# A change to a kernel

A Trainium2 kernel in raw Bass. Each change is traced through the code before it is run; then its result is given, and at the end why.

## The inputs

From the reference program:

~~~python
D_MODEL = 1024
BATCH = 1
SEQ = 256
DEPTH = 1
N_MIXERS = 2
MLSTM_HEADS = 4
MLSTM_DK = 128
MLSTM_DV = D_MODEL // MLSTM_HEADS
MLSTM_CHUNK = 128
QK_WIDTH = MLSTM_HEADS * MLSTM_DK
V_WIDTH = MLSTM_HEADS * MLSTM_DV
N_GATE_COLS = 4 * MLSTM_HEADS
MLSTM_IN_WIDTH = 2 * QK_WIDTH + 2 * V_WIDTH + N_GATE_COLS
FORGET_BIAS = 3.0
POOL_WINDOWS = (2, 4, 8, 16)
POOL_GROUPS = len(POOL_WINDOWS)
POOL_GROUP_WIDTH = D_MODEL // POOL_GROUPS
D_FF = 4 * D_MODEL
PLE_DIM = 256
N_MLSTM_LAYERS = (DEPTH + N_MIXERS - 1) // N_MIXERS
N_POOL_LAYERS = DEPTH // N_MIXERS
EPS = 1e-6
CHUNK = 64
Q_BLOCK = 128
FOX_HEADS = 8
FOX_HEAD_DIM = 64
FOX_WIDTH = FOX_HEADS * FOX_HEAD_DIM
RWKV_HEADS = 8
RWKV_HEAD_DIM = 64
RWKV_WIDTH = RWKV_HEADS * RWKV_HEAD_DIM
W_LORA = 64
A_LORA = 64
G_LORA = 128
GN_EPS = 64e-5
PEER_HEADS = 8
PEER_N_KEYS = 128
PEER_N_EXPERTS = PEER_N_KEYS * PEER_N_KEYS
PEER_HALF = 128
PEER_TOPK = 16
PEER_TOKEN_BLOCK = 128
DN_ALPHA = (2 * DEPTH) ** 0.25
LN_EPS = 1e-5
def setup_inputs(seed=0):
    out = dict(first_inputs(seed))
    for name, value in second_inputs(seed + 1).items():
        if name != "x":
            out[name + "_2"] = value
    return out
def setup_inputs(seed=0):
    import zlib
    import numpy as np
    out = dict(_drawn_inputs(seed))
    spreads = {}
    factors = {'norm_ple': 5.877,
     'ple_gate_b': 26.945,
     'fox_f_bias_2': 38.144,
     'rwkv_w2_2': 8.0,
     'rwkv_k_k_2': 37.732,
     'rwkv_k_a_2': 3.901,
     'rwkv_ln_g_2': 4.872,
     'rwkv_ln_b_2': 33.527,
     'ln1_b_2': 3.963,
     'ln2_b_2': 5.682}
    for name, (base, spread) in spreads.items():
        noise = np.random.default_rng([zlib.crc32(name.encode()), seed]).standard_normal(out[name].shape)
        drawn = base * np.exp(spread * noise) if base else spread * noise
        out[name] = __import__('jax').numpy.asarray(drawn.astype(out[name].dtype))
    for name, factor in factors.items():
        out[name] = (out[name] * factor).astype(out[name].dtype)
    return out
~~~

## The kernel

This version passes the check below. Parts that the changes do not touch are left out, as marked.

~~~python
from contextlib import ExitStack
import concourse.bass as bass
from concourse import mybir
ALU = mybir.AluOpType
ACT = mybir.ActivationFunctionType
F32 = mybir.dt.float32
F32R = mybir.dt.float32r
BF16 = mybir.dt.bfloat16
U32 = mybir.dt.uint32
AX_X = mybir.AxisListType.X
P = 128
S = 256
NT = S // P
D = 1024
# ... lines 15 to 17 left out
GN_EPS = 64e-5
# ... lines 19 to 21 left out
RH, RN = 8, 64
CH_T = 64
NCH = S // CH_T
NPAIR = RH // 2
RW_CHUNKS = (3 * RH * RN + 64 + 64 + 128) // P
DECAY = 0.6065306597126334
NEG = -1.0e30
BLK = 16
PH, NK, TOPK = 8, 128, 16
# ... lines 31 to 36 left out
FIRST = {}
_at = 0
for _name, _n in COUNTS:
    FIRST[_name] = _at
    _at += _n
N_ITEMS = _at
RING = 4
# ... lines 44 to 52 left out
INVERSE = [
# ... lines 54 to 63 left out
def evacuated(upto, adds):
    return sum(r[3] == adds for r in INVERSE[:upto + 1])
def bass_blocks(nc, weights, x_in, p_in, vec_in, rows_in, gate_w_in, lora_in, mb_in, fb_in, out):
    with ExitStack() as ctx:
        base = 16512
        slab = ctx.enter_context(nc.sbuf_tensor("slab", [P, 53208], F32))
        def at(name, shape, dt, offset):
            return nc.alloc_sbuf_tensor_at(name, shape, dt, offset=base + offset)
# ... lines 72 to 75 left out
        WH = at("WH", [P, RING, D], F32R, 40960)
        WL = at("WL", [P, RING, D], F32R, 57344)
# ... lines 78 to 80 left out
        ident = at("ident", [P, P], F32, C0 + 1024)
# ... lines 82 to 88 left out
        eps_c = at("eps_c", [P, 4], F32, C0 + 7296)
        A0 = 81664
        M0 = A0 + 114688
        mask_m = at("mask_m", [P, 2, 2, S], F32, M0)
        fpt = at("fpt", [P, 2, 384], F32, M0)
# ... lines 94 to 100 stand in the diff
        XS = at("XS", [P, NT, D], F32, A0)
        qkT = at("qkT", [P, 2 * MH, S], F32, A0 + 8192)
        v1 = at("v1", [P, NT, MH, MDV + 1], F32, A0 + 16384)
        og = at("og", [P, NT, D], F32, A0 + 24640)
        hacc = at("hacc", [P, NT, D], F32, A0 + 32832)
# ... lines 106 to 121 left out
        SGP = at("SGP", [P, NT, D], F32, A0 + 88064)
# ... lines 123 to 126 left out
        SG = at("SG", [P, NT, 2 * D], F32, A0 + 8192)
        YFH = at("YFH", [P, 4, S], F32R, A0 + 24576)
        YFL = at("YFL", [P, 4, S], F32R, A0 + 28672)
        YRH = at("YRH", [P, 4, S], F32R, A0 + 32768)
        YRL = at("YRL", [P, 4, S], F32R, A0 + 36864)
# ... lines 132 to 137 left out
        BK = at("BK", [P, NPAIR, NCH, 2, CH_T], F32, A0 + 40960)
        CR = at("CR", [P, NPAIR, NCH, 2, CH_T], F32, A0 + 49152)
        PK = at("PK", [P, NCH, 2, NPAIR, P], F32, A0 + 57344)
        BKT = at("BKT", [P, NCH, NPAIR, P], F32, A0 + 73728)
        UV = at("UV", [P, NCH, NPAIR, P], F32, A0 + 81920)
        SH = at("SH", [P, RW_CHUNKS, S], F32, A0 + 90112)
        Z = at("Z", [P, RW_CHUNKS, S + 1], F32, A0 + 57344)
        T = [at(f"T{k}", [P, 4, S], F32, A0 + 57344 + 4096 * k) for k in range(8)]
        GG = at("GG", [P, 4, S], F32, A0 + 104448)
# ... lines 147 to 157 stand in the diff
        S2T = at("S2T", [P, NPAIR, P], F32, A0 + 102400)
        LG1 = at("LG1", [P, D], F32, A0 + 24576)
        LB1 = at("LB1", [P, D], F32, A0 + 28672)
        HS = at("HS", [P, NK, S], F32, A0)
# ... lines 162 to 182 left out
        LG2 = at("LG2", [P, D], F32, 16384)
        LB2 = at("LB2", [P, D], F32, 20480)
        PS = ctx.enter_context(nc.psum_tensor("PS", [P, 8, 512], F32))
        sems = {}
        def sem(name):
            if name not in sems:
                sems[name] = ctx.enter_context(nc.semaphore(name))
            return sems[name]
        w_landed = [sem(f"w_landed{i}") for i in range(RING)]
        w_hi, w_lo, w_used = sem("w_hi"), sem("w_lo"), sem("w_used")
        def col(name, c):
            k = VEC[name] + c
            return vec[:, k:k + 1]
        def plain(ap):
            return ap.bitcast(F32)
        ALL = {}
        def after(name, n=1):
# ... lines 200 to 203 left out
        def _(sp):
# ... lines 205 to 208 left out
            with sp.Fori(1, N_ITEMS // RING) as i:
                for slot in range(RING):
                    n = i * RING
                    sp.wait_ge(w_lo, n + (slot + 1 - RING))
                    sp.dma_start(RAW[:, slot, :], weights[bass.ds(n + slot, 1)].rearrange("a p d -> p (a d)")).then_inc(w_landed[slot], 16)
            for n in range(full, N_ITEMS):
                sp.wait_ge(w_lo, n + 1 - RING)
                sp.dma_start(RAW[:, n % RING, :], weights[n]).then_inc(w_landed[n % RING], 16)
            for t in range(NT):
                sp.wait_ge(sem("y_ready"), t + 1)
# ... lines 219 to 221 left out
        def _(pool):
            made = sem("pool_made")
            count = [0]
            def link(ins):
                count[0] += 1
                ins.then_inc(made, 1)
                pool.wait_ge(made, count[0])
            def keep(view, pattern, base, cm, op, fill=0.0):
                link(nc.gpsimd.affine_select(out=view, in_=view, compare_op=op, fill=fill, base=base,
                                             pattern=pattern, channel_multiplier=cm))
# ... lines 232 to 243 left out
            keep(mask_f[:, :], [[-1, S]], P, 1, ALU.is_ge, NEG)
            link(nc.gpsimd.memset(mask_r[:, :], 1.0))
            for half in range(2):
                v = mask_r[64 * half:64 * half + 64, :]
                keep(v[:, 0:64], [[1, 64]], -1, -1, ALU.is_ge)
                keep(v[:, 64:128], [[1, 64]], 0, -1, ALU.is_ge)
            link(nc.gpsimd.memset(blk_ones[:, :], 0.0))
# ... lines 251 to 262 stand in the diff
                nc.gpsimd.tensor_tensor(WL[:, slot, :], RAW[:, slot, :], plain(WH[:, slot, :]),
                                        ALU.subtract).then_inc(w_lo, 1)
            full = (N_ITEMS // RING) * RING
            with pool.Fori(0, N_ITEMS // RING) as i:
# ... lines 267 to 271 left out
        def _(act):
            A = nc.scalar.activation
            feed_at = [0]
            def split_high(n, slot, used=None):
                act.wait_ge(w_landed[slot], landed_value(n))
                if used is not None:
                    act.wait_ge(w_used, used)
                nc.scalar.copy(WH[:, slot, :], RAW[:, slot, :]).then_inc(w_hi, 1)
            def landed_value(n):
                return 16 * (n // RING + 1)
            def feed(last):
                while feed_at[0] <= min(last + RING - 1, N_ITEMS - 1):
                    n = feed_at[0]
                    split_high(n, n % RING, n + 1 - RING if n >= RING else None)
                    feed_at[0] += 1
            def used(n):
                feed(n)
                act.wait_ge(w_used, n + 1)
# ... lines 290 to 295 left out
            act.dma_start(nfin[:, :], rows_in[0:1, :].broadcast_to([P, D])).then_inc(sem("nfin_landed"), 16)
            def root(r, src, dst, msem):
                act.wait_ge(sem("ms_ready"), msem)
                A(dst, src, ACT.Sqrt).then_inc(sem("sq_ready"), 1)
            def sumsq(r, h_sem, h_val):
                act.wait_ge(sem(h_sem), h_val)
                for t in range(NT):
                    A(XS[:, t, :], H[:, t, :], ACT.Square, accum_out=ST[:, 2 * r + t:2 * r + t + 1]).then_inc(
                        sem("ss_ready"), 1)
            def evac_high(r, gain):
                for c in range(KC):
                    act.wait_ge(sem("tr_ready"), 4 * r + c // 2 + 1)
                    src = PS[:, 4 + c // 2, (c % 2) * S:(c % 2 + 1) * S]
                    A(XH[:, c, :], src, ACT.Copy, scale=col(gain, c) if gain else 1.0).then_inc(sem("xh_ready"), 1)
# ... lines 310 to 312 left out
            nc.scalar.copy(FWH[:, :, :], gw[:, :, 16:24]).then_inc(sem("gwh_ready"), 1)
# ... lines 314 to 388 left out
            A(fr[:, 1, :], fr[:, 0, :], ACT.Abs).then_inc(sem("f_act"), 1)
            act.wait_ge(sem("f_act"), 1)
            A(fr[:, 1, :], fr[:, 1, :], ACT.Exp, scale=-1.0).then_inc(sem("f_act"), 1)
            act.wait_ge(sem("f_act"), 2)
            A(fr[:, 1, :], fr[:, 1, :], ACT.Ln, bias=eps_c[0:FH, 0:1]).then_inc(sem("f_act"), 1)
# ... lines 394 to 401 left out
            nc.scalar.copy(GG[:, :, :].rearrange("p c s -> p (c s)"), PS[:, 0:2, :].rearrange("p b n -> p (b n)")).then_inc(
# ... lines 403 to 407 left out
            A(T[2][:, :, :], T[2][:, :, :], ACT.Exp, scale=-DECAY).then_inc(sem("gdec_ready"), 1)
# ... lines 409 to 425 left out
            def f_pt(h):
# ... lines 427 to 429 left out
                nc.scalar.copy(fpt[:, h % 2, :], PS[:, 6 + h % 2, 0:384]).then_inc(sem("fpt_ready"), 1)
# ... lines 431 to 436 left out
            nc.scalar.copy(YFH[:, :, :].rearrange("p c s -> p (c s)"), PS[:, 0:2, :].rearrange("p b n -> p (b n)")).then_inc(
                sem("yfh_ready"), 1)
            act.wait_ge(sem("bkt_mm"), 1)
            nc.scalar.copy(BKT[:, :, :, :].rearrange("p c q n -> p (c q n)"),
                           PS[:, 0:4, :].rearrange("p b n -> p (b n)")).then_inc(sem("bkt_ready"), 1)
# ... lines 442 to 464 stand in the diff
            act.dma_start(LB1[:, :], rows_in[3:4, :].broadcast_to([P, D])).then_inc(sem("ln1_landed"), 16)
            evac_high(T_MERGED, None)
            feed(FIRST["w_o"] + 7)
            def layer_norm(k, h_val, ms_val):
                act.wait_ge(sem("h_ready"), h_val)
                for t in range(NT):
                    A(XS[:, t, :], H[:, t, :], ACT.Copy, accum_out=ST[:, 80 + 2 * k + t:81 + 2 * k + t]).then_inc(
                        sem("sum_ready"), 1)
                for t in range(NT):
                    act.wait_ge(sem("xc_ready"), 2 * k + t + 1)
# ... lines 475 to 481 stand in the diff
                nc.scalar.copy(QH[:, m, :], PS[:, 4 + m % 4, 0:S]).then_inc(sem("qh_ready"), 1)
            used(FIRST["keys"] + 1)
            for t in range(NT):
                nc.scalar.copy(SC[:, t, :, :].rearrange("p l k -> p (l k)"),
                               PS[:, 4 * t:4 * t + 4, :].rearrange("p b n -> p (b n)")).then_inc(sem("u_bank_free"), 1)
            U0 = FIRST["u"]
            feed(U0 - 1 + 1)
            assert feed_at[0] == U0 + RING
            def u_evac(i, half, static):
                act.wait_ge(w_used, U0 + 4 * i + 2 * half + 2)
# ... lines 492 to 499 left out
            def split_high_dyn(first, rel, c):
                slot = (first + c) % RING
                act.wait_ge(w_landed[slot], 16 * ((first + c) // RING + 1) + 4 * (rel - c))
                act.wait_ge(w_used, rel + (first + 1 - RING))
                nc.scalar.copy(WH[:, slot, :], RAW[:, slot, :]).then_inc(w_hi, 1)
# ... lines 505 to 507 left out
            A(be[:, :, :, :], be[:, :, :, :], ACT.Exp).then_inc(sem("bexp_ready"), 1)
# ... lines 509 to 512 left out
            nc.scalar.copy(GT[:, :], PS[:, 3, 0:S]).then_inc(sem("ijgT_ready"), 1)
# ... lines 514 to 516 left out
            act.wait_ge(w_used, FIRST["v_table"])
            act.dma_start(LG2[:, :], rows_in[4:5, :].broadcast_to([P, D])).then_inc(sem("ln2_landed"), 16)
            act.dma_start(LB2[:, :], rows_in[5:6, :].broadcast_to([P, D])).then_inc(sem("ln2_landed"), 16)
            V0 = FIRST["v_table"]
            def c_high(j, slot, first=False):
                if not first:
                    act.wait_ge(w_used, j + (V0 + 1 - RING))
# ... lines 524 to 534 left out
            act.wait_ge(sem("gated"), 2 * S // 8)
            for c in range(4):
                c_high(NK // 2 + c, c)
            with act.Fori(NK // 8, NK // 4 - 1) as i:
# ... lines 539 to 545 stand in the diff
            tp = nc.tensor.transpose
            def transposes(r, src, name, value):
                if value is not None:
                    pe.wait_ge(sem(name), value)
                for c in range(KC):
                    for t in range(NT):
                        last = tp(PS[:, 4 + c // 2, (c % 2) * S + t * P:(c % 2) * S + (t + 1) * P],
# ... lines 553 to 555 left out
            def split(pairs, dst, start, stop):
                for k, (a, b) in enumerate(pairs):
                    last = mm(dst, a, b, start=start and k == 0, stop=stop and k == len(pairs) - 1)
                return last
            def form_a(first, groups, per_group, xh, xl, bank=lambda g: 2 * (g % 2), free=None, seed=None, ready=None):
                n = first
                for g in range(groups):
                    if free:
                        free(g)
                    if seed:
                        seed(g)
                    for i in range(per_group):
                        if ready and g == 0:
                            ready(i)
                        pe.wait_ge(w_lo, n + 1)
                        for kk in range(2):
                            k = 2 * i + kk
                            wh = WH[:, n % RING, kk * 512:(kk + 1) * 512]
                            wl = WL[:, n % RING, kk * 512:(kk + 1) * 512]
                            for t in range(NT):
                                h, l = xh[:, k, t * P:(t + 1) * P], xl[:, k, t * P:(t + 1) * P]
                                last = split([(h, wh), (h, wl), (l, wh)], PS[:, bank(g) + t, :],
                                             k == 0 and not seed, k == 2 * per_group - 1)
                        last.then_inc(w_used, 1)
                        n += 1
            def form_b(first, count, place, free):
                for m in range(count):
                    n = first + m
                    free(m)
                    pe.wait_ge(w_lo, n + 1)
                    for k in range(KC):
                        wh, wl = WH[:, n % RING, k * P:(k + 1) * P], WL[:, n % RING, k * P:(k + 1) * P]
                        last = split([(wh, XH[:, k, :]), (wh, XL[:, k, :]), (wl, XH[:, k, :])], place(m),
                                     k == 0, k == KC - 1)
                    last.then_inc(w_used, 1)
            def wait(name, value):
                if value > 0:
                    pe.wait_ge(sem(name), value)
# ... lines 594 to 722 left out
            wait("bon_ready", 1)
            wait("gate_out", 4)
            def f_scores(h):
                b = 64 * (h % 2)
                wait("fmax_ready", h - 1)
                for t in range(NT):
                    n = (t + 1) * P
                    dst = PS[:, 4 + h % 2, t * P:t * P + n]
# ... lines 731 to 765 left out
            for c in range(NCH):
                for h2 in range(2):
                    b = 64 * h2
                    for q in range(NPAIR):
                        last = mm(PS[:, 2 * c + h2, q * P:(q + 1) * P],
                                  BK[b:b + 64, q, c, :, :].rearrange("p a t -> p (a t)"),
                                  CR[b:b + 64, q, c, :, :].rearrange("p a t -> p (a t)"), start=True, stop=True)
                    last.then_inc(sem("sc_mm"), 1)
            wait("vp_ready", 1)
            for c in range(NCH):
                for q in range(NPAIR):
                    last = tp(PS[:, 4 + c, q * P:(q + 1) * P], BK[:, q, c, :, :].rearrange("p a t -> p (a t)"),
# ... lines 778 to 818 stand in the diff
                    last = mm(PS[:, 3, q * P:(q + 1) * P], BKT[:, c, q, :], UV[:, c, q, :], start=True, stop=True)
                last.then_inc(sem("su_mm"), 1)
                wait("yt_ready", c)
                for q in range(NPAIR):
# ... lines 823 to 843 stand in the diff
            transposes(T_X2, H, "h_ready", 6)
            wait("xl_ready", 56)
            form_b(FIRST["peer_q"], LISTS, lambda m: PS[:, 4 + m % 4, 0:S], lambda m: wait("ql_ready", m - 3))
            wait("ql_ready", LISTS)
            for i in range(2):
                n = FIRST["keys"] + i
                pe.wait_ge(w_lo, n + 1)
                for j in range(LISTS // 2):
                    l = i * (LISTS // 2) + j
                    wh, wl = WH[:, n % RING, j * NK:(j + 1) * NK], WL[:, n % RING, j * NK:(j + 1) * NK]
# ... lines 854 to 857 left out
                last.then_inc(w_used, 1)
# ... lines 859 to 870 left out
            def u_body(i, phase=None, first=False):
                for c in range(4):
# ... lines 873 to 875 left out
                    pe.wait_ge(w_lo, 4 * i + (U0 + c + 1))
                    for k in range(KC):
                        wh, wl = WH[:, slot, k * P:(k + 1) * P], WL[:, slot, k * P:(k + 1) * P]
                        last = split([(wh, XH[:, k, :]), (wh, XL[:, k, :]), (wl, XH[:, k, :])],
                                     PS[:, c // 2, (c % 2) * S:(c % 2 + 1) * S], k == 0, k == KC - 1)
                    last.then_inc(w_used, 1)
# ... lines 882 to 920 left out
        def _(dve):
# ... lines 922 to 924 left out
            def link(ins):
                steps[0] += 1
                ins.then_inc(step, 1)
                dve.wait_ge(step, steps[0])
            def wait(name, value):
                if value > 0:
                    dve.wait_ge(sem(name), value)
            def used(n):
                dve.wait_ge(w_used, n + 1)
            def mean_eps(dst, src, scale, eps):
                V.tensor_scalar(dst, src, scale, eps, ALU.mult, ALU.add).then_inc(sem("ms_ready"), 1)
# ... lines 936 to 1094 left out
            for g in range(2):
                used(FIRST["ple"] + g)
                k = slice(g * 512, (g + 1) * 512)
                for t in range(NT):
                    ins = V.tensor_tensor(XS[:, t, k], PS[:, 2 * g + t, :], SGP[:, t, k], ALU.mult)
# ... lines 1100 to 1102 left out
            last.then_inc(sem("h_ready"), 1)
# ... lines 1104 to 1108 left out
            last.then_inc(sem("h_ready"), 1)
# ... lines 1110 to 1112 left out
            for m in range(RW_CHUNKS):
                wait("b2_out", m + 1)
                link(V.tensor_tensor(T[4][:, m % 4, :], Z[:, m, 0:S], Z[:, m, 1:S + 1], ALU.subtract))
                V.scalar_tensor_tensor(SH[:, m, :], T[4][:, m % 4, :], col("mu", m), Z[:, m, 1:S + 1], ALU.mult,
                                       ALU.add).then_inc(sem("sh_ready"), 1)
# ... lines 1118 to 1125 left out
            V.tensor_scalar(fr[:, 0, :], PS[0:FH, 2, 0:S], fbias[:, 0:1], None, ALU.add).then_inc(sem("fr_ready"), 1)
            wait("sh_ready", RW_CHUNKS)
            for c in range(4):
                ins = V.tensor_scalar(T[6][:, c, :], SH[:, 4 + c, :], col("k_k", c), None, ALU.mult)
            link(ins)
            V.tensor_tensor(T[7][:, :, :], T[6][:, :, :], T[6][:, :, :], ALU.mult).then_inc(sem("kksq_ready"), 1)
# ... lines 1132 to 1136 left out
            flat = lambda x: x.rearrange("p c s -> p (c s)")
            link(V.tensor_tensor_scan(flat(T[5][:, :, :]), resets[:, :], flat(T[4][:, :, :]), 0.0, ALU.mult, ALU.add))
            V.tensor_tensor(T[2][:, :, :], T[5][:, :, :], T[4][:, :, :], ALU.subtract).then_inc(sem("lg_ready"), 2)
# ... lines 1140 to 1145 left out
            for c in range(4):
                ins = V.tensor_scalar(T[5][:, c, :], T[3][:, c, :], 1.0, col("k_a", c), ALU.subtract, ALU.mult)
            link(ins)
            link(V.scalar_tensor_tensor(T[5][:, :, :], T[5][:, :, :], 1.0, SH[:, 4:8, :], ALU.add, ALU.mult))
            wait("sq_ready", 6)
            link(V.reciprocal(T[7][:, :, :], T[7][:, :, :]))
            V.tensor_tensor(T[6][:, :, :], T[6][:, :, :], T[7][:, :, :], ALU.mult).then_inc(sem("nk_ready"), 1)
            wait("nk_ready", 1)
            link(V.tensor_tensor(T[7][:, :, :], SH[:, 0:4, :], T[5][:, :, :], ALU.mult))
            for c in range(4):
                last = V.tensor_scalar(T[7][:, c, :], T[7][:, c, :], col("r_k", c), None, ALU.mult)
            last.then_inc(sem("bonp_ready"), 1)
# ... lines 1158 to 1171 stand in the diff
                s0 = 64 + 8 * (h % 2)
                V.tensor_tensor_reduce(out=fp[:, h % 2, 0:P], in0=PS[:, 4 + h % 2, 0:P], in1=mask_f[:, P:S], scale=1.0,
                                       scalar=3.0 * NEG, op0=ALU.add, op1=ALU.max, accum_out=ST[:, s0:s0 + 1])
                link(V.tensor_tensor_reduce(out=fp[:, h % 2, P:384], in0=PS[:, 4 + h % 2, P:384], in1=mask_f[:, :],
                                            scale=1.0, scalar=3.0 * NEG, op0=ALU.add, op1=ALU.max,
# ... lines 1177 to 1187 left out
            for h in range(FH):
                if h + 1 < FH:
                    f_max(h + 1)
                f_norm(h)
# ... lines 1192 to 1227 stand in the diff
                    link(V.tensor_tensor(S2T[:, :, :], S2[:, :, :], src, ALU.add))
                    src = S2T[:, :, :]
                    wait("y_mm", c + 1)
                for q in range(NPAIR):
                    last = V.scalar_tensor_tensor(S2[:, q, :], src[:, q, :], GL[:, q, c:c + 1], blk_ones[:, :],
# ... lines 1233 to 1260 stand in the diff
                used(FIRST["p_rwkv"] + 2 * g + 1)
                k = slice(g * 512, (g + 1) * 512)
                for t in range(NT):
                    ins = V.tensor_tensor(flat(T[3][:, 2 * t:2 * t + 2, :]), PS[:, 2 * g + t, :],
                                          SG[:, t, D + g * 512:D + (g + 1) * 512], ALU.mult)
                link(ins)
                for t in range(NT):
                    last = V.tensor_tensor(XS[:, t, k], XS[:, t, k], flat(T[3][:, 2 * t:2 * t + 2, :]), ALU.add)
                last.then_inc(sem("xs_ready"), 1)
            low_half(T_MERGED, None)
            add_to_h(FIRST["w_o"], 4, DN_ALPHA).then_inc(sem("h_ready"), 1)
            def layer_norm(k, gain, shift, landed, root_val, ready):
                for t in range(NT):
                    wait("sum_ready", 2 * k + t + 1)
                    m = ST[:, 80 + 2 * k + t:81 + 2 * k + t]
                    link(V.tensor_scalar(m, m, 1.0 / D, None, ALU.mult))
                    V.tensor_scalar(H[:, t, :], H[:, t, :], m, None, ALU.subtract).then_inc(sem("xc_ready"), 1)
                wait("var_ready", 2 * k + 2)
                r = ST[:, 96 + 2 * k:98 + 2 * k]
                mean_eps(r, ST[:, 88 + 2 * k:90 + 2 * k], 1.0 / D, LN_EPS)
                wait("sq_ready", root_val)
                link(V.reciprocal(r, r))
                wait(landed, 32)
                for t in range(NT):
                    link(V.scalar_tensor_tensor(H[:, t, :], H[:, t, :], r[:, t:t + 1], gain[:, :], ALU.mult, ALU.mult))
# ... lines 1286 to 1292 stand in the diff
                V.tensor_tensor(QL[:, m, :], PS[:, 4 + m % 4, 0:S], plain(QH[:, m, :]), ALU.subtract).then_inc(
                    sem("ql_ready"), 1)
            wait("u_bank_free", NT)
            for t in range(NT):
                def best(values, top, index, lists, n):
                    for r in range(2):
                        for l in range(lists):
                            ins = V.max(top(l)[:, 8 * r:8 * r + 8], values(l))
                        link(ins)
                        for l in range(lists):
                            ins = V.max_index(index(l)[:, 8 * r:8 * r + 8], top(l)[:, 8 * r:8 * r + 8], values(l))
                        link(ins)
                        if r == 0:
                            for l in range(lists):
                                ins = V.match_replace(values(l), top(l)[:, 0:8], values(l), -3.0e38)
# ... lines 1308 to 1343 left out
            def one_hots(phase, i, c, first=False):
                half = iota_f[:, phase * (NK // 2):(phase + 1) * (NK // 2)]
# ... lines 1346 to 1361 left out
            def c_low(j, c):
                dve.wait_ge(sem("ch_ready"), j + 1)
                hs = HS[:, j, :] if isinstance(j, int) else HS[:, bass.ds(j, 1), :].rearrange("p a s -> p (a s)")
                V.tensor_tensor(CL[:, c, :], hs, plain(CH[:, c, :]), ALU.subtract).then_inc(sem("cl_ready"), 1)
# ... lines 1366 to 1390 left out
                    c_low(4 * i + c, c)
            used(N_ITEMS - 1)
            for t in range(NT):
# ... lines 1394 to 1400 stand in the diff
    from concourse.bass_utils import run_bass_kernel_spmd
    a = {k: np.asarray(v) for k, v in inputs.items()}
    def form_a(w):
        k, n = w.shape
        return w.reshape(k // 256, 2, P, n // 512, 512).transpose(3, 0, 2, 1, 4).reshape(-1, P, D)
# ... lines 1406 to 1456 left out
~~~

## The check

Each version is built for the chip and then run in the instruction-level simulator with its race detector on. The run must end, and the outputs must be finite and agree with the reference within bounds. A version can fail by a data race, a semaphore race, a deadlock, NaN or inf, wrong values, a read of memory that it has not written, or a refusal by the build. The simulator fills memory that was never written with NaN and refuses most reads of bytes that still belong to an earlier tile.

## Change 1, to the kernel above

~~~diff
--- before.py
+++ after.py
@@ -94,7 +94,7 @@
         mask_f = at("mask_f", [P, S], F32, M0 + 4096)
         mask_r = at("mask_r", [P, P], F32, M0 + 5120)
         blk_ones = at("blk_ones", [P, P], F32, M0 + 5632)
-        blk16 = at("blk16", [64, 64], F32, M0 + 6144)
+        blk16 = at("blk16", [P, 64], F32, M0 + 6144)
         resets = at("resets", [P, D], BF16, M0 + 6400)
         sel4 = at("sel4", [MH, MH, P], F32, M0 + 8448)
         sel8 = at("sel8", [FH, FH, P], F32, M0 + 10496)
@@ -147,11 +147,13 @@
         BON = at("BON", [P, 4, S], F32, A0 + 108544)
         GL = at("GL", [P, NPAIR, NCH], F32, C0 + 7328)
         LT = at("LT", [P, 2, S], F32, A0 + 112640)
-        MINV = at("MINV", [64, NCH, 8, 64], F32, A0)
-        I0 = {"T0": 8192, "P0": 12288, "P1": 16384, "T1": 20480}
-        inv = {k: at("inv_" + k, [64, 16, 64], F32, v) for k, v in I0.items()}
-        inv["NO"] = at("inv_NO", [64, 16, 64], F32, A0 + 40960)
-        ZS = at("ZS", [64, 512], F32, A0 + 45056)
+        MINV = at("MINV", [P, NCH, NPAIR, P], F32, A0)
+        INV_AT = [{"T0": 8192, "P0": 12288, "P1": 16384, "T1": 20480, "NO": A0 + 32768},
+                  {"T0": A0 + 90112, "P0": A0 + 94208, "P1": A0 + 98304, "T1": A0 + 40960, "NO": A0 + 36864}]
+        inv = [{k: at(f"inv_{k}_{half}", [P, 8, P], F32, v) for k, v in INV_AT[half].items()} for half in range(2)]
+        for half in range(2):
+            inv[half]["X"] = MINV[:, 2 * half:2 * half + 2, :, :].rearrange("p c q n -> p (c q) n")
+        ZS = at("ZS", [P, NPAIR, RN], F32, A0 + 45056)
         S2 = at("S2", [P, NPAIR, P], F32, A0 + 47104)
         YT = at("YT", [P, 4, S], F32, A0 + 90112)
         YC = at("YC", [P, 4, S], F32, A0 + 94208)
@@ -251,12 +253,15 @@
             link(nc.gpsimd.memset(blk_ones[0:64, 0:64], 1.0))
             link(nc.gpsimd.memset(blk_ones[64:128, 64:128], 1.0))
             link(nc.gpsimd.memset(blk16[:, :], 1.0))
-            keep(blk16[:, :], [[-BLK, 64 // BLK], [0, BLK]], 0, 1, ALU.is_ge)
-            keep(blk16[:, :], [[BLK, 64 // BLK], [0, BLK]], BLK - 1, -1, ALU.is_ge)
+            for half in range(2):
+                v = blk16[64 * half:64 * half + 64, :]
+                keep(v, [[-BLK, 64 // BLK], [0, BLK]], 0, 1, ALU.is_ge)
+                keep(v, [[BLK, 64 // BLK], [0, BLK]], BLK - 1, -1, ALU.is_ge)
             link(nc.gpsimd.memset(resets[:, :], 1.0))
             link(nc.gpsimd.memset(resets[:, :].rearrange("p (c t) -> p c t", t=CH_T)[:, :, 0:1], 0.0))
             link(nc.gpsimd.iota(iota_f[:, :], [[1, P]], base=0, channel_multiplier=0,
                                 allow_small_or_imprecise_dtypes=True))
+            link(nc.gpsimd.memset(eps_c[:, 1:2], GN_EPS))
             nc.gpsimd.memset(eps_c[:, 0:1], 1.0).then_inc(sem("consts_ready"), 1)
             def split_low(n, slot):
                 pool.wait_ge(w_hi, n + 1)
@@ -442,23 +447,37 @@
             act.wait_ge(sem("uv_mm"), 1)
             nc.scalar.copy(UV[:, :, :, :].rearrange("p c q n -> p (c q n)"),
                            PS[:, 4:8, :].rearrange("p b n -> p (b n)")).then_inc(sem("uv_ready"), 1)
-            for half in range(2):
-                for k, (_, _, dst, adds, _) in enumerate(INVERSE):
-                    if adds:
-                        continue
-                    act.wait_ge(sem("inv_mm"), half * len(INVERSE) + k + 1)
-                    b = 2 * (k % 4)
-                    nc.scalar.copy(inv[dst][:, :, :].rearrange("p u n -> p (u n)"),
-                                   PS[0:64, b:b + 2, :].rearrange("p b n -> p (b n)")).then_inc(sem("inv_copied"), 1)
+            for k, (_, _, dst, adds, _) in enumerate(INVERSE):
+                if adds:
+                    continue
+                for half in range(2):
+                    act.wait_ge(sem(f"inv_mm{half}"), k + 1)
+                    b = 4 * half + 2 * (k % 2)
+                    nc.scalar.copy(inv[half][dst][:, :, :].rearrange("p u n -> p (u n)"),
+                                   PS[:, b:b + 2, :].rearrange("p b n -> p (b n)")).then_inc(
+                                       sem(f"inv_copied{half}"), 1)
+            feed(FIRST["p_fox"])
             for c in range(NCH):
                 act.wait_ge(sem("u_mm"), c + 1)
-                nc.scalar.copy(UV[0:64, c, :, :].rearrange("p q n -> p (q n)"), PS[0:64, 1, :]).then_inc(sem("u_ready"), 1)
+                for h2 in range(2):
+                    rows = slice(64 * h2, 64 * h2 + 64)
+                    last = nc.scalar.copy(UV[rows, c, :, rows], PS[rows, 1, 0:S].rearrange("p (q n) -> p q n", n=RN))
+                last.then_inc(sem("u_ready"), 1)
+                feed(FIRST["p_fox"] + c)
                 act.wait_ge(sem("y_mm"), c + 1)
                 nc.scalar.copy(YT[:, :, c * CH_T:(c + 1) * CH_T],
                                PS[:, 2, 0:S].rearrange("p (q t) -> p q t", q=NPAIR)).then_inc(sem("yt_ready"), 1)
-            root(0, T[2][:, :, :], T[2][:, :, :], 7)
-            act.wait_ge(sem("yr_ready"), 1)
-            nc.scalar.copy(YRH[:, :, :], YC[:, :, :]).then_inc(sem("yrh_ready"), 1)
+            for b in range(2):
+                act.wait_ge(sem("gn_mm"), 3 + b)
+                var = T[2][:, 2 * b:2 * b + 2, :].rearrange("p c s -> p (c s)")
+                A(var, PS[:, 6 + b, :], ACT.Ln, bias=eps_c[:, 1:2], scale=1.0 / RN).then_inc(sem("gn_act"), 1)
+            act.wait_ge(sem("gn_act"), 2)
+            for b in range(2):
+                var = T[2][:, 2 * b:2 * b + 2, :]
+                A(var, var, ACT.Exp, scale=-0.5).then_inc(sem("rstd_ready"), 1)
+            for b in range(2):
+                act.wait_ge(sem("yr_ready"), b + 1)
+                nc.scalar.copy(YRH[:, 2 * b:2 * b + 2, :], YC[:, 2 * b:2 * b + 2, :]).then_inc(sem("yrh_ready"), 1)
             feed(FIRST["p_rwkv"] + 3)
             act.wait_ge(w_used, FIRST["p_rwkv"])
             act.dma_start(LG1[:, :], rows_in[2:3, :].broadcast_to([P, D])).then_inc(sem("ln1_landed"), 16)
@@ -475,7 +494,7 @@
                     A(XS[:, t, :], H[:, t, :], ACT.Square, accum_out=ST[:, 88 + 2 * k + t:89 + 2 * k + t]).then_inc(
                         sem("var_ready"), 1)
                 root(0, ST[:, 96 + 2 * k:98 + 2 * k], ST[:, 96 + 2 * k:98 + 2 * k], ms_val)
-            layer_norm(0, 5, 8)
+            layer_norm(0, 5, 7)
             evac_high(T_X2, None)
             for m in range(LISTS):
                 used(FIRST["peer_q"] + m)
@@ -539,7 +558,7 @@
                 for c in range(4):
                     split_high_dyn(V0, 4 * i + RING + c, c)
                     c_high(4 * i + RING + c, c)
-            layer_norm(1, 7, 9)
+            layer_norm(1, 7, 8)
         @block.tensor
         def _(pe):
             mm = nc.tensor.matmul
@@ -778,41 +797,50 @@
                               ident[:, :])
             last.then_inc(sem("uv_mm"), 1)
             wait("uv_ready", 1)
+            for k, (a, b, dst, adds, need) in enumerate(INVERSE):
+                for half in range(2):
+                    if k == 0:
+                        wait("inv_in", half + 1)
+                    upto = max(need, k - 2)
+                    wait(f"inv_added{half}", evacuated(upto, True))
+                    wait(f"inv_copied{half}", evacuated(upto, False))
+                    bank = 4 * half + 2 * (k % 2)
+                    for u in range(8):
+                        dst = PS[:, bank + u // 4, (u % 4) * P:(u % 4 + 1) * P]
+                        left = inv[half][a][:, u, :]
+                        if b == "I":
+                            last = tp(dst, left, ident[:, :])
+                        else:
+                            last = mm(dst, left, inv[half][b][:, u, :], start=True, stop=True)
+                    last.then_inc(sem(f"inv_mm{half}"), 1)
             for half in range(2):
-                wait("inv_in", half + 1)
-                adds0 = half * evacuated(len(INVERSE) - 1, True)
-                copies0 = half * evacuated(len(INVERSE) - 1, False)
-                for k, (a, b, dst, adds, need) in enumerate(INVERSE):
-                    upto = max(need, k - 4)
-                    wait("inv_added", adds0 + evacuated(upto, True))
-                    wait("inv_copied", copies0 + evacuated(upto, False))
-                    X = MINV[:, 2 * half:2 * half + 2, :, :].rearrange("p c u n -> p (c u) n")
-                    bank = 2 * (k % 4)
-                    for u in range(16):
-                        dst = PS[0:64, bank + u // 8, (u % 8) * 64:(u % 8 + 1) * 64]
-                        left = X[:, u, :] if a == "X" else inv[a][:, u, :]
-                        if b == "I":
-                            last = tp(dst, left, ident[0:64, 0:64])
-                        else:
-                            last = mm(dst, left, X[:, u, :] if b == "X" else inv[b][:, u, :], start=True, stop=True)
-                    last.then_inc(sem("inv_mm"), 1)
-            wait("inv_added", 2 * evacuated(len(INVERSE) - 1, True))
+                wait(f"inv_added{half}", evacuated(len(INVERSE) - 1, True))
+            def fox_part(c, t):
+                n = FIRST["p_fox"] + c
+                pe.wait_ge(w_lo, n + 1)
+                for kk in range(2):
+                    k = 2 * (c % 2) + kk
+                    wh = WH[:, n % RING, kk * 512:(kk + 1) * 512]
+                    wl = WL[:, n % RING, kk * 512:(kk + 1) * 512]
+                    h, l = YFH[:, k, t * P:(t + 1) * P], YFL[:, k, t * P:(t + 1) * P]
+                    last = split([(h, wh), (h, wl), (l, wh)], PS[:, 4 + 2 * (c // 2) + t, :], k == 0, k == 3)
+                if t:
+                    last.then_inc(w_used, 1)
             for c in range(NCH):
                 wait("s_ready", c)
                 for q in range(NPAIR):
-                    if c:
-                        mm(PS[0:64, 0, q * P:(q + 1) * P], CR[:, q, c, 0, :], S2[:, q, :], start=True, stop=True)
                     for h2 in range(2):
-                        last = mm(PS[0:64, 0, q * P + 64 * h2:q * P + 64 * h2 + 64], PK[:, c, h2, q, 0:64],
-                                  UV[:, c, q, 64 * h2:64 * h2 + 64], start=(c == 0), stop=True,
+                        rows = slice(64 * h2, 64 * h2 + 64)
+                        dst = PS[rows, 0, q * 64:(q + 1) * 64]
+                        if c:
+                            mm(dst, CR[:, q, c, 0, :], S2[:, q, rows], start=True, stop=True)
+                        last = mm(dst, PK[:, c, h2, q, 0:64], UV[:, c, q, rows], start=(c == 0), stop=True,
                                   skip_group_check=True)
                 last.then_inc(sem("z_mm"), 1)
+                fox_part(c, 0)
                 wait("zs_ready", c + 1)
                 for q in range(NPAIR):
-                    for h2 in range(2):
-                        k = q * P + 64 * h2
-                        last = mm(PS[0:64, 1, k:k + 64], MINV[:, c, h2 * NPAIR + q, :], ZS[:, k:k + 64], start=True,
-                                  stop=True)
+                    last = mm(PS[:, 1, q * 64:(q + 1) * 64], MINV[:, c, q, :], ZS[:, q, :], start=True, stop=True)
                 last.then_inc(sem("u_mm"), 1)
                 wait("u_ready", c + 1)
                 for q in range(NPAIR):
@@ -823,21 +851,21 @@
                     if c:
                         mm(PS[:, 2, q * 64:(q + 1) * 64], S2[:, q, :], CR[:, q, c, 1, :], start=True, stop=True)
                     for h2 in range(2):
-                        last = mm(PS[64 * h2:64 * h2 + 64, 2, q * 64:(q + 1) * 64], UV[:, c, q, 64 * h2:64 * h2 + 64],
-                                  PK[:, c, h2, q, 64:128], start=(c == 0), stop=True,
-                                  skip_group_check=True)
+                        rows = slice(64 * h2, 64 * h2 + 64)
+                        last = mm(PS[rows, 2, q * 64:(q + 1) * 64], UV[:, c, q, rows], PK[:, c, h2, q, 64:128],
+                                  start=(c == 0), stop=True, skip_group_check=True)
                 last.then_inc(sem("y_mm"), 1)
+                fox_part(c, 1)
             wait("yt_ready", NCH)
             for b in range(2):
-                last = mm(PS[:, 4 + b, :], blk_ones[:, :], YT[:, 2 * b:2 * b + 2, :], start=True, stop=True)
-            last.then_inc(sem("gn_mm"), 1)
-            wait("ysq_ready", 1)
+                wait("pf_out", b + 1)
+                mm(PS[:, 4 + b, :], blk_ones[:, :], YT[:, 2 * b:2 * b + 2, :], start=True, stop=True).then_inc(
+                    sem("gn_mm"), 1)
             for b in range(2):
-                last = mm(PS[:, 6 + b, :], blk_ones[:, :], T[0][:, 2 * b:2 * b + 2, :], start=True, stop=True)
-            last.then_inc(sem("gn_mm"), 1)
-            form_a(FIRST["p_fox"], 2, 2, YFH, YFL)
-            wait("yrl_ready", 1)
-            form_a(FIRST["p_rwkv"], 2, 2, YRH, YRL, free=lambda g: wait("pf_out", g + 1))
+                wait("ysq_ready", b + 1)
+                mm(PS[:, 6 + b, :], blk_ones[:, :], T[0][:, 2 * b:2 * b + 2, :], start=True, stop=True).then_inc(
+                    sem("gn_mm"), 1)
+            form_a(FIRST["p_rwkv"], 2, 2, YRH, YRL, ready=lambda i: wait("yrl_ready", i + 1))
             transposes(T_MERGED, XS, "xs_ready", 10)
             wait("xl_ready", 48)
             form_a(FIRST["w_o"], 2, 4, XH, XL)
@@ -1158,14 +1186,20 @@
             link(V.tensor_tensor(T[4][:, :, :], T[6][:, :, :], T[3][:, :, :], ALU.mult))
             chunked = lambda x: x.rearrange("p c (n t) -> p (c n) t", t=CH_T)
             part = lambda x, k: x[:, :, :, k, :].rearrange("p q c t -> p (q c) t")
-            V.tensor_tensor(part(BK, 0), chunked(T[4][:, :, :]), chunked(T[1][:, :, :]), ALU.mult)
-            V.tensor_tensor(part(BK, 1), chunked(T[5][:, :, :]), chunked(T[1][:, :, :]), ALU.mult)
+            for h2 in range(2):
+                rows = slice(64 * h2, 64 * h2 + 64)
+                for k, src in ((h2, T[4]), (1 - h2, T[5])):
+                    V.tensor_tensor(part(BK[rows], k), chunked(src[rows]), chunked(T[1][rows]), ALU.mult)
             V.tensor_tensor(part(CR, 0), chunked(T[6][:, :, :]), chunked(T[2][:, :, :]), ALU.mult)
             V.tensor_tensor(part(CR, 1), chunked(SH[:, 0:4, :]), chunked(T[0][:, :, :]), ALU.mult).then_inc(
                 sem("bk_ready"), 1)
             wait("bon_mm", 1)
             V.tensor_tensor(flat(BON[:, :, :]), PS[:, 6:8, :].rearrange("p b n -> p (b n)"), flat(SH[:, 8:12, :]),
                             ALU.mult).then_inc(sem("bon_ready"), 1)
+            wait("bon_ready", 1)
+            for c in range(4):
+                ins = V.tensor_scalar(BON[:, c, :], BON[:, c, :], col("ln_b", c), None, ALU.add)
+            link(ins)
             def f_max(h):
                 wait("fs_mm", h + 1)
                 wait("fpt_mm", h - 1)
@@ -1192,36 +1226,51 @@
             wait("yfh_ready", 1)
             V.tensor_tensor(flat(YFL[:, :, :]), PS[:, 0:2, :].rearrange("p b n -> p (b n)"),
                             flat(plain(YFH[:, :, :])), ALU.subtract).then_inc(sem("yfl_ready"), 1)
+            V.memset(MINV[:, :, :, :], 0.0)
+            for half in range(2):
+                V.memset(inv[half]["P0"][:, :, :], 0.0)
+                ins = V.memset(inv[half]["NO"][:, :, :], 0.0)
+            link(ins)
             for c in range(NCH):
                 for h2 in range(2):
                     wait("sc_mm", 2 * c + h2 + 1)
                     last = V.tensor_tensor(PK[:, c, h2, :, :], PS[:, 2 * c + h2, :].rearrange("p (q n) -> p q n", n=P),
                                            mask_r[:, :].unsqueeze(1).broadcast_to([P, NPAIR, P]), ALU.mult)
             link(last)
-            V.memset(part(BK, 0), 0.0)
-            V.tensor_copy(part(BK, 1), chunked(SH[:, 8:12, :])).then_inc(sem("vp_ready"), 1)
+            for h2 in range(2):
+                rows = slice(64 * h2, 64 * h2 + 64)
+                V.memset(part(BK[rows], h2), 0.0)
+                last = V.tensor_copy(part(BK[rows], 1 - h2), chunked(SH[rows, 8:12, :]))
+            last.then_inc(sem("vp_ready"), 1)
             wait("uv_mm", 1)
             for half in range(2):
                 cs = slice(2 * half, 2 * half + 2)
-                A_ = PK[0:64, cs, :, :, 0:64].rearrange("p c a q n -> p (c a q) n")
-                X = MINV[:, cs, :, :].rearrange("p c u n -> p (c u) n")
-                bc = lambda m: m.unsqueeze(1).broadcast_to([64, 16, 64])
-                link(V.scalar_tensor_tensor(inv["P0"][:, :, :], A_, -1.0, bc(blk16[:, :]), ALU.mult, ALU.mult))
-                V.scalar_tensor_tensor(inv["NO"][:, :, :], A_, -1.0, inv["P0"][:, :, :], ALU.mult, ALU.subtract)
-                V.tensor_tensor(X, inv["P0"][:, :, :], bc(ident[0:64, 0:64]), ALU.add).then_inc(sem("inv_in"), 1)
-                wait("inv_in", half + 1)
-                for k, (_, _, dst, adds, _) in enumerate(INVERSE):
-                    if not adds:
-                        continue
-                    wait("inv_mm", half * len(INVERSE) + k + 1)
-                    b = 2 * (k % 4)
-                    V.tensor_tensor(X.rearrange("p u n -> p (u n)"), X.rearrange("p u n -> p (u n)"),
-                                    PS[0:64, b:b + 2, :].rearrange("p b n -> p (b n)"), ALU.add).then_inc(
-                        sem("inv_added"), 1)
-                    wait("inv_added", half * evacuated(len(INVERSE) - 1, True) + evacuated(k, True))
+                I = inv[half]
+                for h2 in range(2):
+                    r = slice(64 * h2, 64 * h2 + 64)
+                    A_ = PK[r, cs, h2, :, 0:64]
+                    quad = lambda x: x[r, :, r].rearrange("p (c q) n -> p c q n", c=2)
+                    diag = blk16[r, :].unsqueeze(1).unsqueeze(1).broadcast_to([64, 2, NPAIR, 64])
+                    eye = ident[r, r].unsqueeze(1).broadcast_to([64, 8, 64])
+                    link(V.scalar_tensor_tensor(quad(I["P0"]), A_, -1.0, diag, ALU.mult, ALU.mult))
+                    V.scalar_tensor_tensor(quad(I["NO"]), A_, -1.0, quad(I["P0"]), ALU.mult, ALU.subtract)
+                    last = V.tensor_tensor(MINV[r, cs, :, r].rearrange("p c q n -> p (c q) n"), I["P0"][r, :, r], eye,
+                                           ALU.add)
+                last.then_inc(sem("inv_in"), 1)
+            wait("inv_in", 2)
+            for k, (_, _, dst, adds, _) in enumerate(INVERSE):
+                if not adds:
+                    continue
+                for half in range(2):
+                    wait(f"inv_mm{half}", k + 1)
+                    b = 4 * half + 2 * (k % 2)
+                    X = inv[half]["X"].rearrange("p u n -> p (u n)")
+                    wait(f"inv_added{half}", evacuated(k - 1, True))
+                    V.tensor_tensor(X, X, PS[:, b:b + 2, :].rearrange("p b n -> p (b n)"), ALU.add).then_inc(
+                        sem(f"inv_added{half}"), 1)
             for c in range(NCH):
                 wait("z_mm", c + 1)
-                V.tensor_scalar(ZS[:, :], PS[0:64, 0, :], -1.0, None, ALU.mult).then_inc(sem("zs_ready"), 1)
+                V.tensor_scalar(ZS[:, :, :].rearrange("p q n -> p (q n)"), PS[:, 0, 0:S], -1.0, None, ALU.mult).then_inc(sem("zs_ready"), 1)
                 wait("su_mm", c + 1)
                 src = PS[:, 3, :].rearrange("p (q n) -> p q n", n=P)
                 if c:
@@ -1233,28 +1282,30 @@
                                                   ALU.mult, ALU.mult)
                 last.then_inc(sem("s_ready"), 1)
                 wait("s_ready", c + 1)
-            wait("gn_mm", 1)
-            link(V.scalar_tensor_tensor(flat(YC[:, :, :]), PS[:, 4:6, :].rearrange("p b n -> p (b n)"), -1.0 / RN,
-                                        flat(YT[:, :, :]), ALU.mult, ALU.add))
-            V.tensor_tensor(T[0][:, :, :], YC[:, :, :], YC[:, :, :], ALU.mult).then_inc(sem("ysq_ready"), 1)
-            wait("gn_mm", 2)
-            mean_eps(flat(T[2][:, :, :]), PS[:, 6:8, :].rearrange("p b n -> p (b n)"), 1.0 / RN, GN_EPS)
-            wait("sq_ready", 7)
-            link(V.reciprocal(T[2][:, :, :], T[2][:, :, :]))
-            link(V.tensor_tensor(YC[:, :, :], YC[:, :, :], T[2][:, :, :], ALU.mult))
-            for c in range(4):
-                ins = V.tensor_scalar(YC[:, c, :], YC[:, c, :], col("ln_g", c), col("ln_b", c), ALU.mult, ALU.add)
-            link(ins)
-            link(V.tensor_tensor(YC[:, :, :], YC[:, :, :], BON[:, :, :], ALU.add))
-            V.tensor_tensor(YC[:, :, :], YC[:, :, :], GG[:, :, :], ALU.mult).then_inc(sem("yr_ready"), 1)
-            wait("yrh_ready", 1)
-            V.tensor_tensor(YRL[:, :, :], YC[:, :, :], plain(YRH[:, :, :]), ALU.subtract).then_inc(sem("yrl_ready"), 1)
-            for g in range(2):
-                used(FIRST["p_fox"] + 2 * g + 1)
-                k = slice(g * 512, (g + 1) * 512)
-                for t in range(NT):
-                    last = V.tensor_tensor(XS[:, t, k], PS[:, 2 * g + t, :], SG[:, t, k], ALU.mult)
-                last.then_inc(sem("pf_out"), 1)
+                if c % 2:
+                    g = c // 2
+                    used(FIRST["p_fox"] + c)
+                    k = slice(g * 512, (g + 1) * 512)
+                    for t in range(NT):
+                        last = V.tensor_tensor(XS[:, t, k], PS[:, 4 + 2 * g + t, :], SG[:, t, k], ALU.mult)
+                    last.then_inc(sem("pf_out"), 1)
+            two = lambda x, b: flat(x[:, 2 * b:2 * b + 2, :])
+            for b in range(2):
+                wait("gn_mm", b + 1)
+                link(V.scalar_tensor_tensor(two(YC, b), PS[:, 4 + b, :], -1.0 / RN, two(YT, b), ALU.mult, ALU.add))
+                V.tensor_tensor(two(T[0], b), two(YC, b), two(YC, b), ALU.mult).then_inc(sem("ysq_ready"), 1)
+            for b in range(2):
+                wait("rstd_ready", b + 1)
+                link(V.tensor_tensor(two(YC, b), two(YC, b), two(T[2], b), ALU.mult))
+                for c in (2 * b, 2 * b + 1):
+                    ins = V.scalar_tensor_tensor(YC[:, c, :], YC[:, c, :], col("ln_g", c), BON[:, c, :], ALU.mult,
+                                                 ALU.add)
+                link(ins)
+                V.tensor_tensor(two(YC, b), two(YC, b), two(GG, b), ALU.mult).then_inc(sem("yr_ready"), 1)
+            for b in range(2):
+                wait("yrh_ready", b + 1)
+                V.tensor_tensor(two(YRL, b), two(YC, b), two(plain(YRH), b), ALU.subtract).then_inc(
+                    sem("yrl_ready"), 1)
             wait("pf_out", 2)
             for g in range(2):
                 wait("xs_ready", 8 + g)
@@ -1286,7 +1337,7 @@
                     ins = V.tensor_tensor(H[:, t, :], H[:, t, :], shift[:, :], ALU.add)
                     if ready == "y_ready" or t == NT - 1:
                         ins.then_inc(sem(ready), 1)
-            layer_norm(0, LG1, LB1, "ln1_landed", 8, "h_ready")
+            layer_norm(0, LG1, LB1, "ln1_landed", 7, "h_ready")
             low_half(T_X2, None)
             for m in range(LISTS):
                 wait("qh_ready", m + 1)
@@ -1394,7 +1445,7 @@
                 last = V.scalar_tensor_tensor(H[:, t, :], H[:, t, :], DN_ALPHA,
                                               PS[:, 2 * t:2 * t + 2, :].rearrange("p b n -> p (b n)"), ALU.mult, ALU.add)
             last.then_inc(sem("h_ready"), 1)
-            layer_norm(1, LG2, LB2, "ln2_landed", 9, "y_ready")
+            layer_norm(1, LG2, LB2, "ln2_landed", 8, "y_ready")
 def kernel(**inputs):
     import numpy as np
     import concourse.bacc as bacc
~~~

### Trace

1. The hunks in order.
- `blk16` grows to 128 partitions, same columns.
- `MINV` becomes `[P, NCH, NPAIR, P]` at `A0`. The `inv` buffers are split per half, and `ZS` becomes `[P, NPAIR, RN]`.
- Pool builds `blk16` per half and sets `eps_c[:, 1:2]`.
- ACT interleaves the halves of the inverse, copies U diagonally, feeds `p_fox` items inside the scan, and takes rstd as Ln then Exp. Later `ms_ready` values drop by one.
- PE runs both halves in banks 0-3 and 4-7. It adds `fox_part` to the scan (banks 4-7), rewrites z, u and y, and changes the `gn_mm` waits.
- DVE swaps the B/K order for odd heads, folds `ln_b` into `BON`, zeroes and fills the block-diagonal inputs, and writes `XS` inside the scan when `c % 2`.
- DVE then does the group norm per half, and the root counts become 7 and 8.

2. Sizes of the inverse buffers. `[P, 8, P]` F32 is 4096 bytes per partition, as `[64, 16, 64]` was.
- Half 0: 8192 to 24576, plus `A0+32768` (the YRH bytes).
- Half 1: `A0+90112`, `+94208` and `+98304` (SH chunks 0:12), `A0+40960` (first half of BK), and `A0+36864` (the YRL bytes).
- `ZS` is 1024 bytes at `A0+45056`, ending at 46080 below `S2` at 47104.
- `MINV` is 4·4·128·4 = 8192 bytes, `A0` to `A0+8192`.

Does half 1's P1 clobber `SH[8:12]` before `vp_ready` reads it? P1 is written only by ACT after an inverse matmul, which follows `inv_in`, which follows that copy on DVE. T1 over BK is written after `uv_mm`. Both close. Earlier users of `A0+32768` in left-out lines are not visible.

3. Initialisation. `P0`, `NO` and `MINV` are memset on all partitions and linked, then the diagonal quadrants are written. `T0`, `P1` and `T1` are copied whole from PSUM. Every byte read has a writer.

4. Layout of odd heads. For rows 64:128, `k = 1 - h2 = 0` holds T5 and `k = 1` holds T4, so B's score rows are 64:128, where `A_ = PK[r, cs, h2, :, 0:64]` reads. V goes to part `1 - h2` and zero to part `h2`. After the transpose, UV's diagonal blocks are zero and the off-diagonal blocks hold V. ACT then writes `UV[rows, c, :, rows]`, the diagonal. z, y and the state update contract matching rows, and `blk_ones` masks the cross-head product. This is consistent.

5. Inverse semaphores. `upto = max(need, k - 2)` matches two bank pairs per half. At k = 0, `need` must be at least -1 for the slice to be empty, as with `k - 4` before. DVE waits `inv_added{half}` to `evacuated(k - 1, True)` before its read-modify-write: zero for k = 0. Each count has one engine incrementing. No cycle appears.

6. Feeding. At `u_ready` c, `feed(p_fox + c)` goes to item p_fox+c+3 and needs `w_used` ≥ p_fox+c, given by `fox_part(c-1, 1)`, already issued by PE. For c = 0 this adds nothing new. `fox_part(c, 0)` needs item p_fox+c, fed earlier. No deadlock shows.

7. PSUM in the scan. `fox_part` writes bank `4 + 2*(c//2) + t`: 4, 5 for c = 0, 1 and 6, 7 for c = 2, 3. The group opens at k = 0 and ends at k = 3, alone in its bank. z writes bank 0 in two partition halves. A start clears only bits over the bank by the quadrants written, per the Trainium skill's PSUM page, and each pair finishes before the next start in those quadrants. Bank 3's last read precedes `pf_out` 2, which PE meets before `p_rwkv`. Clean.

8. The moved `XS` write. In the scan, DVE now does
`if c % 2: ... last = V.tensor_tensor(XS[:, t, k], PS[:, 4 + 2 * g + t, :], SG[:, t, k], ALU.mult)`.
`XS = at("XS", [P, NT, D], F32, A0)` and `MINV = at("MINV", [P, NCH, NPAIR, P], F32, A0)` share bytes. Is any MINV chunk still to be read?
- MINV chunk c: 2048 bytes at `A0 + 2048c`. Chunk 2 is `A0+4096` to `A0+6144`.
- At c = 1, g = 0, k = 0:512. t = 0 writes `A0` to `A0+2048` (chunk 0, already used). t = 1 writes `A0+4096` to `A0+6144`, exactly chunk 2.
- At c = 3, g = 1: t = 0 writes chunk 1's bytes and t = 1 chunk 3's. Both are already used, since `used(p_fox + 3)` follows u of c = 3.

9. Is chunk 2 read afterwards? At c = 2, PE executes `wait("zs_ready", c + 1)`, i.e. 3, then `mm(PS[:, 1, ...], MINV[:, c, q, :], ZS[:, q, :], ...)`. The third `zs_ready` comes from DVE's `ZS` write at c = 2, queued after the `XS` writes of c = 1. The Trainium skill states VectorE's queue is strict FIFO and a held-free start still flushes the pipe between ops. PE therefore reads chunk 2 after `XS` has replaced it, on every schedule. The old code wrote `XS` only after the scan had ended, so this overlap was harmless there.

10. Kind of failure. Is it unordered? DVE's write and PE's read are joined through `zs_ready`. DVE's own earlier `inv_added` writes to chunk 2 precede it by waits. So no race: the gated fox projection stands in for the inverse of chunk 2. Those numbers are finite, U of c = 2 is wrong, and the state and y of c = 2 and 3 follow. Group norm then bounds the result, so overflow is unlikely.

11. Remaining places, briefly. T[2] uses Ln with `scale=1/RN` and bias GN_EPS, then Exp of -0.5: the correct rstd. The `ln_b` fold is algebraically the same. The `ms_ready` and `sq_ready` counts 7 and 8 follow from dropping one root. New operands: U copies and quadrant ops keep equal start partitions, and PSUM is touched only by PE, ACT and DVE.

12. Weighing. The one fault found is certain on all schedules: `XS[:, 1, 0:512]` destroys `MINV[:, 2]` before u of c = 2. Nothing printed fails earlier. The forecast is finite, wrong output for tokens 128 to 255.

Verdict before the run: it gives wrong values (chance of passing: 4 in 100).

### Result

The version was refused by the build.

~~~text
AssertionError: scalar_tensor_tensor: in0 lowers to [[4096, 64], [1024, 2], [128, 4], [1, 64]], which has 3 free dimensions of more than one element; the compiler back end takes at most two besides the partition dimension (contiguous dimensions merge: slice or rearrange the operand so that they do, or issue one scalar_tensor_tensor per outer index) (the compiler back end: "ScalarTensorTensor instruction requires 2D or 3D inputs")
  line 1505, in kernel: bass_blocks(nc, *args, out)
  line 948, in bass_blocks: @block.vector
  line 1255, in _: link(V.scalar_tensor_tensor(quad(I["P0"]), A_, -1.0, diag, ALU.mult, ALU.mult))
~~~

## Trying a fix

The build stops at line 1255, `link(V.scalar_tensor_tensor(quad(I["P0"]), A_, -1.0, diag, ALU.mult, ALU.mult))`; lines 948 and 1505 are its callers. The change's `A_ = PK[r, cs, h2, :, 0:64]` steps 1024 over 2 chunks, 128 over 4 pairs and 1 over 64 columns. Fixing `h2` leaves 4·128 = 512 elements per chunk against the step of 1024, so nothing merges: three free dimensions where two are allowed. The `NO` line reads the same operand. A repair needs one call per chunk; the outputs already merge. Separately, steps 8 and 9 hold: `XS` at c = 1 replaces `MINV` chunk 2 before its use. That write must follow `su_mm` 3, so g = 0 moves to c = 2 and stays inside the scan, without new memory.

~~~diff
--- before.py
+++ after.py
@@ -1249,10 +1249,12 @@
                 for h2 in range(2):
                     r = slice(64 * h2, 64 * h2 + 64)
-                    A_ = PK[r, cs, h2, :, 0:64]
-                    quad = lambda x: x[r, :, r].rearrange("p (c q) n -> p c q n", c=2)
-                    diag = blk16[r, :].unsqueeze(1).unsqueeze(1).broadcast_to([64, 2, NPAIR, 64])
+                    diag = blk16[r, :].unsqueeze(1).broadcast_to([64, NPAIR, 64])
                     eye = ident[r, r].unsqueeze(1).broadcast_to([64, 8, 64])
-                    link(V.scalar_tensor_tensor(quad(I["P0"]), A_, -1.0, diag, ALU.mult, ALU.mult))
-                    V.scalar_tensor_tensor(quad(I["NO"]), A_, -1.0, quad(I["P0"]), ALU.mult, ALU.subtract)
+                    for c in range(2):
+                        A_ = PK[r, 2 * half + c, h2, :, 0:64]
+                        units = slice(NPAIR * c, NPAIR * (c + 1))
+                        p0, no = I["P0"][r, units, r], I["NO"][r, units, r]
+                        link(V.scalar_tensor_tensor(p0, A_, -1.0, diag, ALU.mult, ALU.mult))
+                        V.scalar_tensor_tensor(no, A_, -1.0, p0, ALU.mult, ALU.subtract)
                     last = V.tensor_tensor(MINV[r, cs, :, r].rearrange("p c q n -> p (c q) n"), I["P0"][r, :, r], eye,
                                            ALU.add)
@@ -1283,7 +1285,7 @@
                 last.then_inc(sem("s_ready"), 1)
                 wait("s_ready", c + 1)
-                if c % 2:
-                    g = c // 2
-                    used(FIRST["p_fox"] + c)
+                if c > 1:
+                    g = c - 2
+                    used(FIRST["p_fox"] + 2 * g + 1)
                     k = slice(g * 512, (g + 1) * 512)
                     for t in range(NT):
~~~

Each call now has free dimensions 4 and 64, and units 4c to 4c+3 match the order of `MINV`. At c = 2 the `XS` write covers chunks 0 and 2, both read by then; at c = 3 it covers 1 and 3. `pf_out` still reaches 2, and banks 4 and 5 are not rewritten before it. Code after line 1255 has not been built yet, `plain(YRH)` on an unsliced tensor included, and left-out memory users remain a risk, so success is likely but not sure. Chance of passing: 66 in 100.

The patched version passed the check.

The run confirms that this patch cures the refusal: each operand now builds. It reverses no layout of the change, and was not run on a chip. The `XS` move was not tested alone. It gives up gating group 0 at c = 1, and four linked `P0` calls become eight. "That write must follow `su_mm` 3" is too strict: the last read of `MINV` chunk 2 is counted by `u_mm` 3, and separate memory would serve too. "A repair needs one call per chunk" is too strict as well: the message also allows a rearranged operand whose dimensions merge.

## Why change 1 failed

The rule comes from the builder's message: contiguous dimensions merge, and the limit counts the free dimensions of more than one element that remain after merging. The old `PK[0:64, cs, :, :, 0:64]` kept both values of the third dimension, so chunk, `a` and `q` formed one run of 16. Taking a single `h2` broke that run.

On a chip. The build refuses this version, so no program exists and nothing reaches a chip.

The trace in hindsight. Step 11 fell short: "quadrant ops keep equal start partitions" is true, but the step checked partitions and memories and never the operands' free dimensions. Step 4 quoted the very `PK` slice and checked only which rows it reads. Counting its unmerged free dimensions there would have given three, the count that the build refuses for `scalar_tensor_tensor`. Step 12's "Nothing printed fails earlier" was therefore false, and so was its forecast of a finite, wrong output: the build stops before any run.

Steps 8 and 9 found a second fault that was never run by itself; its addresses recount correctly. The patched version removes it by writing group 0 at c = 2, after the wait for the third `su_mm`, when u of c = 2 has been computed.

Step 9's support was loose. The Trainium skill's VectorE page says that an instruction that is not held starts before the pipe empties, and that the flush is no visibility fence. "On every schedule" in step 9 and "no race" in step 10 rest on the wait for the third `zs_ready`, not on that flush.

To carry over. When a change alters the slicing or layout of an operand, for instance by fixing an index in the middle of a slice that used to merge into one run, recompute each operand's strides and count the free dimensions that remain, against what that instruction accepts.
